# A change to a kernel

A Trainium2 kernel in raw Bass. Each change is traced through the code before it is run; then its result is given, and at the end why.

## The inputs

From the reference program:

~~~python
D_MODEL = 1024
BATCH = 1
SEQ = 1024
DEPTH = 1
DEC_BATCH = 1
DEC_SEQ = 512
PAST_LEN = 128
D_MIX = D_MODEL
HEAD_DIM = 64
CONV_W = 3 * D_MIX // 8
FOURIER_W = D_MIX // 4
SGU_W = D_MIX - CONV_W - FOURIER_W
CONV_HEADS = CONV_W // HEAD_DIM
FOURIER_GROUPS = FOURIER_W // HEAD_DIM
SGU_HEADS = SGU_W // HEAD_DIM
CONV_K = 3
CHUNK = 128
IN_W = 3 * CONV_W + FOURIER_W + 2 * SGU_W
SPLITS = (CONV_W, 2 * CONV_W, 3 * CONV_W, 3 * CONV_W + FOURIER_W, 3 * CONV_W + FOURIER_W + SGU_W)
N_EXPERTS = 16
CAPACITY_FACTOR = 2
D_EXPERT = D_MODEL
N_MOD = 6
EPS = 1e-6
kernel_name = 'hybrid_parallel_conv_fourier_sgu_ec_moe_encoder'
_drawn_inputs = setup_inputs
def setup_inputs(seed: int = 0) -> dict:
    key = jax.random.key(seed)
    ks = jax.random.split(key, 24)
    nrm = jax.random.normal
    f32 = jnp.float32
    return {
        'x_prompt': nrm(ks[0], (BATCH, SEQ, D_MODEL), f32),
        'x_sample': nrm(ks[1], (DEC_BATCH, DEC_SEQ, D_MODEL), f32),
        'c_prompt': nrm(ks[2], (BATCH, D_MODEL), f32),
        'c_sample': nrm(ks[3], (DEC_BATCH, D_MODEL), f32),
        'w_ada': nrm(ks[4], (DEPTH, D_MODEL, N_MOD * D_MODEL), f32) * (0.5 * D_MODEL ** -0.5),
        'b_ada': nrm(ks[5], (DEPTH, N_MOD * D_MODEL), f32) * 0.02,
        'g_mix': 1.0 + 0.02 * nrm(ks[6], (DEPTH, D_MODEL), f32),
        'w_in': nrm(ks[7], (DEPTH, D_MODEL, IN_W), f32) * D_MODEL ** -0.5,
        'conv_w': nrm(ks[8], (DEPTH, CONV_K, CONV_W), f32) * CONV_K ** -0.5,
        'g_sgu': 1.0 + 0.02 * nrm(ks[9], (DEPTH, SGU_W), f32),
        'w_spatial': nrm(ks[10], (DEPTH, SGU_HEADS, CHUNK, CHUNK), f32) * CHUNK ** -0.5,
        'b_spatial': 1.0 + 0.02 * nrm(ks[11], (DEPTH, SGU_HEADS, CHUNK), f32),
        'g_grp': 1.0 + 0.02 * nrm(ks[12], (DEPTH, D_MIX), f32),
        'w_out': nrm(ks[13], (DEPTH, D_MIX, D_MODEL), f32) * D_MIX ** -0.5,
        'g_ffn': 1.0 + 0.02 * nrm(ks[14], (DEPTH, D_MODEL), f32),
        'w_router': nrm(ks[15], (DEPTH, D_MODEL, N_EXPERTS), f32) * D_MODEL ** -0.5,
        'w_gate': nrm(ks[16], (DEPTH, N_EXPERTS, D_MODEL, D_EXPERT), f32) * D_MODEL ** -0.5,
        'w_up': nrm(ks[17], (DEPTH, N_EXPERTS, D_MODEL, D_EXPERT), f32) * D_MODEL ** -0.5,
        'w_down': nrm(ks[18], (DEPTH, N_EXPERTS, D_EXPERT, D_MODEL), f32) * D_EXPERT ** -0.5,
        'g_final': 1.0 + 0.02 * nrm(ks[19], (D_MODEL,), f32),
    }
def setup_inputs(seed=0):
    import zlib
    import numpy as np
    out = dict(_drawn_inputs(seed))
    spreads = {}
    factors = {'g_mix': 5.952,
     'g_sgu': 8.0,
     'b_spatial': 8.0,
     'g_grp': 8.0,
     'g_ffn': 8.0,
     'g_final': 2.829}
    for name, (base, spread) in spreads.items():
        noise = np.random.default_rng([zlib.crc32(name.encode()), seed]).standard_normal(out[name].shape)
        drawn = base * np.exp(spread * noise) if base else spread * noise
        out[name] = __import__('jax').numpy.asarray(drawn.astype(out[name].dtype))
    for name, factor in factors.items():
        out[name] = (out[name] * factor).astype(out[name].dtype)
    return out
~~~

## The kernel

This version passes the check below. Parts that the changes do not touch are left out, as marked.

~~~python
import itertools
import numpy as np
import concourse.bass as bass
from concourse import mybir
P = 128
D = 1024
KB = D // P
W = (1024, 512)
BASE = (0, W[0])
TOK = sum(W)
NT = TOK // P
GT = 4
# ... lines 13 to 22 left out
NE = 16
CAP_P, CAP_S = 2 * W[0] // NE, 2 * W[1] // NE
CAP = CAP_P + CAP_S
# ... lines 26 to 31 stand in the diff
RAW = 4
SPL = 6
FIRST_F = 4
FB = D // P
FIN_ORDER = tuple(range(T0[1], NT)) + tuple(range(TL[0]))
# ... lines 37 to 47 left out
BLOCKS = (range(0, 3), range(3, 5), range(5, 8))
# ... lines 49 to 54 left out
FIRST = (("zf", 0), ("zf", 1))
AB_JOBS = (2, 1)
WO_AHEAD = {("zb", 0): 5, ("zb", 1): 6, ("zc", 2): 7, ("za", 2): 1, ("zb", 2): 2}
def z_steps(s):
    order = ["zf0", "zf1", "zv0", "zv1", "ab0", "vt0", "zv2", "vt1", "zu0", "vt2", "zu1", "zu2", "zc0", "sv0", "za0", "zb0",
             "zc1", "za1", "ssq2", "zb1", "zc2", "za2", "zb2"]
    out, blocks, ada = [], 0, 0
    for name in order:
        step = (name[:-1], int(name[-1]))
# ... lines 64 to 73 stand in the diff
    for s in range(2):
        for kind, i in z_steps(s):
            if kind == "ada":
                out.append(("ada", i))
# ... lines 78 to 86 left out
def bank_events():
    events = []
    def opened(*key):
        events.append(("open", key))
# ... lines 91 to 99 left out
        for half in range(2):
# ... lines 101 to 124 left out
    for s in range(2):
# ... lines 126 to 187 left out
        if s == 0:
            for kind, i in FIRST:
                opened(kind, 1, i, 0)
            x_blocks(1, 0, 4, KB)
            for kind, i in FIRST:
                filled(kind, 1, i, 0)
# ... lines 194 to 199 stand in the diff
    job("lg", 1, 3)
    job("lt", 1, 3)
# ... lines 202 to 209 stand in the diff
    return (j + 4) % SPL
def drainer_of(key):
    name = key[0]
    if name in ("adam", "mod", "ada"):
# ... lines 214 to 220 left out
    if name == "ab":
        return "dve" if key[3] else "act"
# ... lines 223 to 230 stand in the diff
    for n, (what, key) in enumerate(events):
        if what == "fill":
            left[home[key]] = n + (LATE_V if key[:3] == ("zv", 0, 1) else 0)
            now_open.discard(home[key])
        elif what == "close":
            b = home[key]
            left[b], user[b] = n, before[key]
            now_open.discard(b)
        elif key[0] == "xe":
            home[key], before[key] = key[1], user.get(key[1])
            user[key[1]] = key
            now_open.add(key[1])
        elif key in ADA_HALF:
            home[key] = 7
# ... lines 245 to 251 stand in the diff
    return home, before
def dft_constants():
# ... lines 254 to 273 left out
def encoder_kernel(nc, a, y_p, y_s):
    K = 1024
    base = (nc.sbuf_base + 63) // 64 * 64
    def at(name, offset, shape, dt=F32):
        return nc.alloc_sbuf_tensor_at(name, [P] + shape, dt, offset=base + int(offset))
# ... lines 279 to 284 left out
    brow_r = at("brow_r", 76 * K, [N_ADA, AW])
    brow_m = at("brow_m", 80 * K, [2, AW])
    stage_m = at("stage_m", 82 * K, [2, AW])
    stage_r = at("stage_r", 80 * K, [2, AW])
# ... lines 289 to 303 left out
    SQ = [pair(f"SQ{k}_", o, lambda w: [w]) for k, o in enumerate(((164, 166), (176, 172), (156, 162)))]
    sqt = [pair(f"sqt{k}_", o, lambda w: [w]) for k, o in enumerate(((160, 164), (180, 174), (160, 164)))]
# ... lines 306 to 311 stand in the diff
    gffn_b = at("gffn_b", 92 * K, [D])
    h2T = at("h2T", 180 * K, [KB, P])
# ... lines 314 to 327 left out
    xe = at("xe", 32 * K, [2, D])
# ... lines 329 to 345 left out
    gtf_b = at("gtf_b", 184 * K, [2, D])
# ... lines 347 to 361 left out
    silw = small("silw", [KB, 32])
# ... lines 363 to 366 left out
    silc = small("silc", [16])
# ... lines 368 to 397 left out
    ps = nc.alloc_psum_tensor("ps", [P, 8, GW], F32)
    mod_d = nc.dram_tensor("mod_d", [2, 6 * D], F32).ap()
# ... lines 400 to 403 left out
    def sems(*names):
        return [sem(n) for n in names]
# ... lines 406 to 409 left out
    home, before = bank_plan(events)
# ... lines 411 to 422 left out
    def wait_filled(eng, *key):
        eng.wait_ge(bank_filled, index[key] + 1)
    def wait_drained(eng, *key):
        eng.wait_ge(drained[drainer[key]], nth[key])
    def bank(*key):
        return ps[:, home[key], :]
# ... lines 429 to 434 left out
    stream = weight_stream()
    raw_n = {c: n for n, c in enumerate(stream)}
    split_n = {c: n for n, c in enumerate(c for c in stream if c[0] in ("wi", "wo"))}
    ring = [c for c in stream if c[0] == "wi"]
    ring_n = {c: n for n, c in enumerate(ring)}
    first_s = min(n for n, c in enumerate(ring) if c[1] == 1)
    splits = list(split_n)
    ws_in = [sem(f"ws_in{i}") for i in range(RS)]
    ws_hi, ws_lo, ada_used, folded = sems("ws_hi", "ws_lo", "ada_used", "folded")
# ... lines 444 to 446 left out
    def wait_used(eng, c):
        wait_filled(eng, c[2], c[1], c[3], NG[c[1]] - 1)
    def split_may_go(c, ahead):
        if ahead[0] == "wo":
# ... lines 451 to 456 stand in the diff
    def wait_h2t_free(eng, s, t):
        if T0[s] + t:
            wait_filled(eng, "lg", *((s, t - 1) if t else (s - 1, TL[s - 1] - 1)))
    def wait_lgt_free(eng, s, t):
        if T0[s] + t:
            wait_filled(eng, "lt", *((s, t - 1) if t else (s - 1, TL[s - 1] - 1)))
    rows_in, small_in, wsp_in, bsp_in = sems("rows_in", "small_in", "wsp_in", "bsp_in")
# ... lines 464 to 470 stand in the diff
    raw_in = [sem(f"raw_in{i}") for i in range(RAW)]
    gfin_in, fin_in, fin_out = sem("gfin_in"), [sem(f"fin_in{i}") for i in range(NT)], sems("fin_out_prompt", "fin_out_sample")
    xe_in, scattered, late_rounds = sems("xe_in", "scattered", "late_rounds")
    sp_tick, pool_tick = sems("sp_tick", "pool_tick")
    dve_step, act_step = sems("dve_step", "act_step")
    ones_set, silw_zero, silc_ready, silw_ready = sems("ones_set", "silw_zero", "silc_ready", "silw_ready")
    ssx_ready, ssx_by_dve, std_x, xn_ready = sems("ssx_ready", "ssx_by_dve", "std_x", "xn_ready")
    gsm_ready, ht_mod, hT_hi, hT_lo = sems("gsm_ready", "ht_mod", "hT_hi", "hT_lo")
    var_v, std_v, v_ready, conv_done = sems("var_v", "std_v", "v_ready", "conv_done")
    y_hi, y_lo, sq_done, sq_added, std_y, rsy_ready = sems("y_hi", "y_lo", "sq_done", "sq_added", "std_y", "rsy_ready")
    gsf_ready, x2_ready, ss2_ready, std_2, h2_ready, h2_first, x2_first, half_sum = sems(
        "gsf_ready", "x2_ready", "ss2_ready", "std_2", "h2_ready", "h2_first", "x2_first", "half_sum")
    sel_ready, wrt_in, exp_in, exp_out, aff_ready, topk_ready, routed = sems(
        "sel_ready", "wrt_in", "exp_in", "exp_out", "aff_ready", "topk_ready", "routed")
    w_hi, w_split = sems("w_hi", "w_split")
    t_filled, t_hi, t_lo = sems("t_filled", "t_hi", "t_lo")
    gu_filled, lo_copied, gu_summed = sems("gu_filled", "lo_copied", "gu_summed")
    silu_done, hid_done, hid_hi, hid_lo = sems("silu_done", "hid_done", "hid_hi", "hid_lo")
    d_used, ysl_copied, ye_sum, ye_ready, ye_free = sems("d_used", "ysl_copied", "ye_sum", "ye_ready", "ye_free")
    gate_cur, idx_cur, first_rows, prompt_in, prompt_hi, prompt_lo = sems(
        "gate_cur", "idx_cur", "first_rows", "prompt_in", "prompt_hi", "prompt_lo")
    ssf_ready, rsf_ready, fin_ready, mean_ready = sems("ssf_ready", "rsf_ready", "fin_ready", "mean_ready")
    first_filled, first_cols, first_lo, first_silu, first_done, first_hi, first_copied, first_part = sems(
        "first_filled", "first_cols", "first_lo", "first_silu", "first_done", "first_hi",
        "first_copied", "first_part")
    accg_in, sample_sum, prompt_sum, ssr_ready, sample_rows, prompt_rows, rows_out = sems(
# ... lines 497 to 505 left out
    w_in, w_ada, w_out = a["w_in"][0], a["w_ada"][0], a["w_out"][0]
# ... lines 507 to 513 left out
    def load_chunk(eng, e, j):
# ... lines 515 to 521 left out
        eng.dma_start(dst, src).then_inc(raw_in[j % RAW], 16)
    with nc.Block() as block:
        @block.sync
        def _(sp):
            def load_stream(n):
                c = stream[n]
                if n >= RS:
                    last = stream[n - RS]
                    if last[0] == "dft":
                        wait_filled(sp, ("even", "odd")[last[2]], last[1], 1)
                    elif last[0] == "ada":
                        if last[1] % KB == KB - 1:
                            wait_filled(sp, "ada", last[1] // KB)
                        else:
                            sp.wait_ge(ada_used, last[1] + 1 - last[1] // KB)
                    else:
                        sp.wait_ge(ws_lo, split_n[last] + 1)
# ... lines 539 to 552 left out
                sp.dma_start(slot, src).then_inc(ws_in[n % RS], 16)
            def load_x(s, g):
                sp.dma_start(xg[s][:, g, :, :], x_of[s][GW * g:GW * (g + 1), :].rearrange("(t p) d -> p t d", p=P)
# ... lines 556 to 561 stand in the diff
                while n_next[0] < stop:
                    load_stream(n_next[0])
                    n_next[0] += 1
            load_x(0, 0)
            stream_until(stream[len(FIRST)])
            for n in range(2 * KB):
                half, k = n // KB, n % KB
                if n == KB:
                    load_x(0, 1)
                    stream_until(stream[len(FIRST) + 1])
                src = w_ada[P * k:P * (k + 1), 0:2 * D].rearrange("p (a h n) -> p a h n", a=2, h=2)[:, :, half, :]
                sp.dma_start(ada_w[:, k // GT, half, k % GT, :].rearrange("p (a n) -> p a n", a=2), src
                             ).then_inc(ada_in[n], 16)
# ... lines 575 to 580 stand in the diff
                sp.wait_ge(sq_done, KB * (s + 1))
                load_xr(T0[s])
                load_xr(T0[s] + 1)
                sp.dma_start(gffn_b[:, :], a["g_ffn"].to_broadcast([P, D])).then_inc(ffn_in, 16)
                wait_filled(sp, "ssq", s, 1)
                sp.dma_start(gsf_b[:, :], mod_d[s:s + 1, 4 * D:5 * D].to_broadcast([P, D])).then_inc(ffn_in, 16)
                if s == 0:
                    for n in range(RS):
                        load_stream(n_next[0])
                        n_next[0] += 1
# ... lines 591 to 596 stand in the diff
                        wait_filled(sp, "out", 0, GT - 1, 1, 1)
                        load_x(1, 0)
                    if s == 0 and t == TL[0] - 1:
# ... lines 600 to 614 stand in the diff
                    sp.sem_inc(sp_tick, 1)
                    if j < N_CH - RAW:
                        load_chunk(sp, e, j + RAW)
                    else:
                        load_chunk(sp, e + 1, j + RAW - N_CH)
            def load_fin(n):
                tt = FIN_ORDER[n]
                sp.dma_start(fin[n][:, :], acc_d[P * tt:P * (tt + 1), :]).then_inc(fin_in[n], 16)
            def store_fin(n):
                tt = FIN_ORDER[n]
                sp.wait_ge(fin_ready, n + 1)
                sp.dma_start(out_rows(tt), fin[n][:, :]).then_inc(fin_out[seq_of[tt]], 16)
            def wait_split(j):
                sp.wait_ge(w_split, (NE - 1) * N_CH + j + 1)
            for j in range(N_CH - RAW):
# ... lines 630 to 634 left out
                if j == 4:
                    sp.wait_ge(ye_free, NE)
                    sp.wait_ge(t_filled, NE * 4)
# ... lines 638 to 652 left out
            sp.wait_ge(gu_filled, NE * FB)
# ... lines 654 to 660 left out
            for s in range(2):
                sp.wait_ge(fin_out[s], 16 * TL[s])
            sp.wait_ge(rows_out, 32)
        @block.gpsimd
        def _(pool):
# ... lines 666 to 668 left out
            pool.memset(silw[:, :, :], 0.0).then_inc(silw_zero, 1)
            pool.memset(brow_m[:, :, :], 0.0).then_inc(brow_zero, 1)
            pool.memset(brow_r[:, :, :], 0.0).then_inc(brow_zero, 1)
# ... lines 672 to 691 stand in the diff
                                 ).then_inc(idx_cur, 1)
                pool.wait_ge(idx_cur, copies)
                pool.sem_inc(pool_tick, 1)
                pool.indirect_dma_start(xe[:, 0, :], None, h2_d, bass.IndirectOffsetOnAxis(ap=icur[:, 0:1], axis=0)
                                        ).then_inc(xe_in, 16)
                pool.indirect_dma_start(xe[:, 1, 0:D // 2], None, h2_half,
# ... lines 698 to 713 left out
            pool.wait_ge(ws_lo, len(splits))
            wait_filled(pool, "odd", 1, 1)
            for i in range(GT):
                pool.wait_ge(h2_out[i], 16 * TL[0] // GT)
            pool.tensor_copy(icur[:, 0:1], rowg[:, 0, 0:1]).then_inc(idx_cur, 1)
# ... lines 719 to 724 stand in the diff
                pool.wait_ge(w_hi, j + 1)
                pool.tensor_tensor(wlo[:, slot_at(j), cols], raw[:, j, cols], whi[:, slot_at(j), cols].bitcast(F32),
                                   ALU.subtract).then_inc(w_split if j < 3 else first_part, 1)
            for i in range(2):
                pool.wait_ge(x2_out[i], 16 * NT // 2)
            for i in range(GT):
                pool.wait_ge(h2_out[i], 16 * NT // GT)
            pool.nop().then_inc(ye_free, 1)
            pool.wait_ge(first_rows, 1)
            pool.indirect_dma_start(xe[:, 1, 0:D // 2], None, h2_half,
                                    bass.IndirectOffsetOnAxis(ap=icur[:, 1:2], axis=0)).then_inc(xe_in, 16)
            pool.wait_ge(t_lo, 4)
            for n in range(2):
# ... lines 738 to 743 stand in the diff
                gather(e + 1, e * 2 + 2)
                scatter(e, e * 2 + 3)
# ... lines 746 to 774 left out
        def _(act):
# ... lines 776 to 781 left out
            def drain(ins, *key):
                assert drainer[key] == "act"
                ins.then_inc(drained["act"], 1)
            def split_hi(c):
                n = raw_n[c]
                act.wait_ge(ws_in[n % RS], 16 * (n // RS + 1))
# ... lines 788 to 803 left out
                act.activation(dst, wraw[:, n % RS, :], ACT.Copy).then_inc(ws_hi, 1)
# ... lines 805 to 808 left out
            def split_next(n=1):
                for _ in range(n):
                    split_hi(splits[n_split[0]])
# ... lines 812 to 818 left out
                          ).then_inc(rows_in, 16)
            wait_drained(act, "vec")
# ... lines 821 to 827 stand in the diff
                tt = T0[s] + GT * g
# ... lines 829 to 846 left out
            def hT_drains(s, g, pairs):
                act.wait_ge(gsm_ready, 2 if pairs.stop <= 2 else 4)
                cols = slice(GW * g, GW * (g + 1))
                for i in pairs:
# ... lines 851 to 860 left out
                    drain(act.activation(hT[s][:, 0, 2 * i, cols], tmp, ACT.Copy), "hT", s, g, 2 * i)
                    act.wait_ge(ht_mod, n + 1)
                    act.activation(hT[s][:, 0, 2 * i + 1, cols], ht_d[s][n % 2][:, :], ACT.Copy).then_inc(hT_hi, 1)
# ... lines 864 to 887 left out
            def mixers(s):
# ... lines 889 to 892 left out
                for g in range(NG[s]):
                    cols = slice(GW * g, GW * (g + 1))
                    for kind, i in FIRST:
                        wait_filled(act, kind, s, i, g)
                        drain(act.activation(zfT[s][:, i, cols], bank(kind, s, i, g), ACT.Copy), kind, s, i, g)
                for n, (kind, i) in enumerate(z_steps(s)):
# ... lines 899 to 907 left out
                    for g in range(NG[s]):
                        cols = slice(GW * g, GW * (g + 1))
                        if kind == "zc":
# ... lines 911 to 913 left out
                            drain(act.activation(zca[s][:, cols], bank("zc", s, i, g), ACT.Copy), "zc", s, i, g)
# ... lines 915 to 930 left out
                    if kind == "ab":
                        if s:
                            act.wait_ge(h2_ready, T0[1])
                        for par in range(2):
# ... lines 935 to 937 left out
                            drain(act.activation(out, bank("ab", s, par, 0), ACT.Copy), "ab", s, par, 0)
# ... lines 939 to 954 left out
            def y_split_hi(s, blocks):
                for b in blocks:
                    act.activation(Yhl[s][:, :, b, 0, :], Y[s][:, b, :].rearrange("p (g n) -> p g n", n=GW), ACT.Copy,
                                   scale=VT[:, V_GGRP + b:V_GGRP + b + 1]).then_inc(y_hi, 1)
            def mixers_end(s):
# ... lines 960 to 966 left out
                y_split_hi(s, range(3))
# ... lines 968 to 974 stand in the diff
                                         bank("even", s, fb)[:, 0:half].rearrange("p (q k) -> p q k", q=2), ACT.Copy),
                          "even", s, fb)
                w_out_hi(1)
                for fb in range(2):
                    wait_drained(act, "odd", s, fb)
# ... lines 980 to 992 left out
            def last_squares():
                tt = NT - 1
                for n, ready in enumerate((x2_first, x2_ready)):
                    cols = slice(GW * n, GW * (n + 1))
                    act.wait_ge(ready, 1 if n == 0 else NT)
# ... lines 998 to 1004 left out
                act.wait_ge(ss2_ready, NT)
                act.activation(rs2[:, tt:tt + 1], ssh[:, 1:2], ACT.Sqrt, bias=ss2[:, tt:tt + 1], scale=1.0 / D
                               ).then_inc(std_2, 1)
            def lg_drain(s, t):
                wait_filled(act, "lg", s, t)
                wait_lgt_free(act, s, t)
                drain(act.activation(lgT[:, :], bank("lg", s, t)[:, 0:P], ACT.Copy), "lg", s, t)
            def split(e, j, free=None):
# ... lines 1013 to 1015 left out
                act.activation(whi[:, slot_at(j), :], raw[:, j % RAW, :], ACT.Copy).then_inc(w_hi, 1)
            def prompt_tokens_hi():
                for k in range(4):
                    act.wait_ge(prompt_in, k + 1)
                    act.activation(xT[:, k:k + 5:4, 0:CAP_P], first_of(k, 0, CAP_P), ACT.Copy).then_inc(prompt_hi, 1)
            def residual(s):
                act.wait_ge(ones_set, 2)
                for t in range(TL[s]):
# ... lines 1024 to 1026 left out
                    for h in range(2) if tt < NT - 1 else ():
# ... lines 1028 to 1033 left out
                        drain(act.activation(x2[:, tt % 2, GW * h:GW * (h + 1)], bank("out", s, t, NORMS[0], h), ACT.Copy,
# ... lines 1035 to 1094 left out
            def first_sample_lo(i):
                act.wait_ge(gu_filled, 2 * i + 2)
                act.activation(sl[0:CAP_S, i, :], ps[CAP_S:2 * CAP_S, 2 + i, :], ACT.Copy).then_inc(lo_copied, 2)
# ... lines 1098 to 1100 left out
            def first_half():
# ... lines 1102 to 1106 left out
                act.activation(xs1[:, :, 0:CAP_S], sample_of(range(KB)), ACT.Copy).then_inc(t_hi, 4)
# ... lines 1108 to 1120 left out
            def tokens_hi(e):
                for k in range(4):
                    act.wait_ge(t_filled, e * 4 + (k + 1))
                    act.activation(xT[:, k:k + 5:4, 0:CAP],
                                   ps[:, k, 0:2 * CAP].rearrange("p (a n) -> p a n", a=2), ACT.Copy).then_inc(t_hi, 1)
            def hidden_hi(e, f):
                act.wait_ge(hid_done, e * FB + (f + 1))
                act.activation(hid[:, f, 0:CAP], hidf[:, f % 2, :], ACT.Copy).then_inc(hid_hi, 1)
# ... lines 1129 to 1137 left out
            def sample_low(free):
                act.wait_ge(*free)
                act.activation(ysl[0:CAP_S, :].rearrange("p (a n) -> p a n", a=2), ps[CAP_S:2 * CAP_S, 6:8, :],
                               ACT.Copy).then_inc(ysl_copied, 1)
            def expert(e, last=False, first=0):
                for f in range(first, FB):
                    b = 2 * (f % 2)
                    act.wait_ge(gu_filled, e * FB + (f + 1))
                    act.activation(gu_l[:, f % 2, :, :], ps[:, b:b + 2, CAP:2 * CAP], ACT.Copy).then_inc(lo_copied, 1)
# ... lines 1147 to 1178 left out
            for i in range(2):
                act.wait_ge(x2_out[i], 16 * NT // 2)
            for i in range(GT):
                act.wait_ge(h2_out[i], 16 * NT // GT)
# ... lines 1183 to 1191 left out
        def _(pe):
            order = [0]
            def open_bank(*key):
                assert events[order[0]] == ("open", key), (key, events[order[0]])
                order[0] += 1
                if before[key]:
                    wait_drained(pe, *before[key])
                return bank(*key)
# ... lines 1200 to 1206 left out
            def keep_clock(n, *key):
                for _ in range(n):
                    pe.transpose(bank(*key)[:, 0:P], ident[:, :], ident[:, :])
            def mm(out, lhsT, rhs, start, stop):
                return pe.matmul(out, lhsT, rhs, start=start, stop=stop, skip_group_check=True)
# ... lines 1212 to 1223 left out
            def mod_columns(half):
                open_bank("mod", half)
                wait_drained(pe, "adam", half)
# ... lines 1227 to 1230 left out
            def ada(c):
                n, k = c // KB, c % KB
                if k == 0:
                    open_bank("ada", n)
                at_n = raw_n["ada", c]
                pe.wait_ge(ws_in[at_n % RS], 16 * (at_n // RS + 1))
                for j in range(4):
                    ins = mm(ada_bank("ada", n)[32 * j:32 * (j + 1), :], silw[:, k, :],
                             wraw[:, at_n % RS, AW * j:AW * (j + 1)], k == 0, k == KB - 1)
                    if j < 3:
                        continue
                    if k < KB - 1:
# ... lines 1243 to 1248 stand in the diff
                    out = open_bank("hT", s, g, b)
                    for t in range(GT):
# ... lines 1251 to 1256 left out
            def z_first(s, g, i):
                if i == 0:
                    for kind, b in FIRST:
                        open_bank(kind, s, b, g)
                if i == 0:
                    for kind, b in FIRST:
                        pe.wait_ge(ws_lo, split_n["wi", s, kind, b] + 1)
# ... lines 1264 to 1287 left out
            def w_in_block(s, kind, i):
                c = ("wi", s, kind, i)
                out = [open_bank(kind, s, i, g) for g in range(NG[s])]
                pe.wait_ge(ws_lo, split_n[c] + 1)
# ... lines 1292 to 1375 left out
            def sequence_dft(s):
                quarter = W[s] // 4
                for par, name in enumerate(("even", "odd")):
# ... lines 1379 to 1382 left out
                    pe.wait_ge(ws_in[n % RS], 16 * (n // RS + 1))
# ... lines 1384 to 1395 left out
            def w_out_tile(s, t):
                tile = slice(P * (t % GT), P * (t % GT + 1))
                for k in NORMS:
# ... lines 1399 to 1403 left out
                    blocks = BLOCKS[k]
                    out = [open_bank("out", s, t, k, h) for h in range(2)]
                    if t == 0 and s == 0:
                        pe.wait_ge(ws_lo, max(split_n["wo", b] for b in blocks) + 1)
# ... lines 1408 to 1457 left out
            def first_tokens():
                for k in range(4):
# ... lines 1460 to 1464 left out
                    tr.then_inc(prompt_in, 1)
# ... lines 1466 to 1518 left out
                            x_blocks(1, 0, 2 * i + 4, 2 * i + 6)
# ... lines 1520 to 1526 stand in the diff
            affinity_rows(1)
            def sample_tokens():
                pe.wait_ge(xe_in, 32)
                for k in range(4):
                    pe.transpose(sample_of(range(k, k + 5, 4)), xe[:, 1, P * k:P * (k + 1)], ident[:, :]).then_inc(t_filled, 1)
# ... lines 1532 to 1539 left out
            def first_low(j):
                pe.wait_ge(w_split, j + 1)
                for k in range(KB):
                    ins = mm(first_out(j), xT[:, k, 0:CAP_P], wlo[:, slot_at(j), CW * k:CW * (k + 1)], False,
# ... lines 1544 to 1546 left out
            def first_sample(j):
                for k in range(KB):
                    for part in (whi, wlo):
                        ins = mm(ps[:, 2 + j // 2, CW * (j % 2):CW * (j % 2 + 1)], xs1[:, k, :],
                                 part[:, slot_at(j), CW * k:CW * (k + 1)], j % 2 == k == 0 and part is whi,
                                 j % 2 == 1 and k == KB - 1 and part is wlo)
# ... lines 1553 to 1560 stand in the diff
            for j in range(1, 4):
                first_high(j)
# ... lines 1563 to 1571 stand in the diff
                    for i in range(2):
                        cols = slice(P * (k + 4 * i), P * (k + 4 * i + 1))
                        pe.transpose(ps[:, k, CAP * i:CAP * i + CAP_P], xe[:, 0, cols], ident[:, :])
                    both = ps[:, k, 0:2 * CAP].rearrange("p (a n) -> p a n", a=2)[:, :, CAP_P:CAP]
                    pe.transpose(both, xe[:, 1, P * k:P * (k + 1)], ident[:, :]).then_inc(t_filled, 1)
            def product(out, slot, f):
                for k in range(KB):
# ... lines 1579 to 1582 left out
                    mm = pe.matmul(out[:, 0:2 * CAP], whi[:, slot, w], xT[:, k, :], start=k == 0, stop=k == KB - 1,
# ... lines 1584 to 1588 left out
            def down(e, k):
                for f in (2 * k, 2 * k + 1):
                    part = slice(0, CAP_P), slice(2 * CAP - CAP_P, 2 * CAP)
# ... lines 1592 to 1600 left out
                    for n in range(2):
                        w = slice(D * (f % 2) + GW * n, D * (f % 2) + GW * (n + 1))
                        pe.matmul(ps[:, 6 + n, :], both, whi[:, slot_at(8 + k), w], start=start, stop=False)
                        mm = pe.matmul(ps[:, 6 + n, :], both, wlo[:, slot_at(8 + k), w], start=False, stop=stop)
                mm.then_inc(d_used, 1)
# ... lines 1606 to 1637 left out
            def first_half():
                pe.wait_ge(hid_done, FIRST_F)
                for f in range(FIRST_F):
# ... lines 1641 to 1652 stand in the diff
                ins.then_inc(first_cols, 1)
            def expert(e, last=False, first=0):
# ... lines 1655 to 1694 left out
        def _(dve):
# ... lines 1696 to 1703 left out
            def split_lo(c):
                dve.wait_ge(ws_hi, split_n[c] + 1)
                pair_of = wo[:, c[1], :, :] if c[0] == "wo" else slot_of(c)
                dve.tensor_tensor(pair_of[:, 1, :], wraw[:, raw_n[c] % RS, :], pair_of[:, 0, :].bitcast(F32),
                                  ALU.subtract).then_inc(ws_lo, 1)
# ... lines 1709 to 1724 left out
            def ada_drain(n):
                cols = stage_r[:, n % 2, :]
                wait_filled(dve, "ada", n)
                if n >= 2:
                    dve.wait_ge(mod_out[n % 2], 32)
                drain(dve.tensor_tensor(cols, ada_bank("ada", n), brow_r[:, n, :], ALU.add), "ada", n)
# ... lines 1731 to 1920 left out
                    drain(dve.tensor_tensor(e, e, o, ALU.subtract), "odd", s, fb)
# ... lines 1922 to 1988 left out
            def residual(s):
                dve.wait_ge(gtm_in, 16 * (s + 1))
                for t in range(TL[s]):
# ... lines 1992 to 2025 left out
                    if t == 0:
                        dve.wait_ge(ffn_in, 48 * (s + 1))
# ... lines 2028 to 2133 left out
            def mod_drain(half):
                dve.wait_ge(brow_in, 16 * 6)
                wait_filled(dve, "adam", half)
                drain(dve.tensor_tensor(stage_m[:, half, :], ada_bank("adam", half), brow_m[:, half, :], ALU.add),
# ... lines 2138 to 2144 stand in the diff
                    dve.scalar_tensor_tensor(out=gsm[:, s, half, :, :], in0=modT[:, half, :, 2:4, s], scalar=1.0,
                                             in1=gmix, op0=ALU.add, op1=ALU.mult).then_inc(gsm_ready, 1)
                dve.wait_ge(gsm_ready, 2 * half + 2)
            x_norm(0, 0)
            split_next(len(FIRST))
# ... lines 2150 to 2206 left out
            def outputs(e):
# ... lines 2208 to 2212 left out
                for n in range(2):
                    cols = slice(GW * n, GW * (n + 1))
                    dve.scalar_tensor_tensor(out=ye[:, 0, cols], in0=ps[:, 4 + n, :], scalar=gcur[:, 0:1],
                                             in1=gtf_b[:, 0, cols], op0=ALU.mult, op1=ALU.mult).then_inc(ye_ready, 1)
# ... lines 2217 to 2266 left out
            def last_outputs():
                e = NE - 1
                y = yel[0:CAP_S, 1, :]
                def prompt_half(n):
                    cols = slice(GW * n, GW * (n + 1))
                    dve.wait_ge(d_used, NE * 4 - 2 + n)
                    dve.scalar_tensor_tensor(out=yel[:, 0, cols], in0=ps[:, 4 + n, :], scalar=gcur[:, 0:1],
                                             in1=gtf_b[:, 0, cols], op0=ALU.mult, op1=ALU.mult).then_inc(ye_ready, 1)
# ... lines 2275 to 2320 left out
            dve.wait_ge(hid_hi, FIRST_F)
            dve.tensor_tensor(hid[:, 0:FIRST_F, CAP + CAP_S:2 * CAP], bank("cols", 0).rearrange("p (f n) -> p f n", f=FIRST_F),
# ... lines 2323 to 2328 stand in the diff
                first_sample_hidden(i)
            split(0, 7)
            dve.wait_ge(first_hi, 1)
            dve.tensor_tensor(hid[:, 0:FIRST_F, CAP:CAP + CAP_S],
                              bank("cols", 1)[:, 0:FIRST_F * CAP_S].rearrange("p (f n) -> p f n", f=FIRST_F),
                              hid[:, 0:FIRST_F, CAP_P:CAP].bitcast(F32), ALU.subtract).then_inc(hid_lo, 2 * FIRST_F)
            dve.wait_ge(gtf_in, 32)
# ... lines 2336 to 2340 left out
_INS = ["x_prompt", "x_sample", "c_prompt", "c_sample", "w_ada", "b_ada", "g_mix", "w_in", "conv_w", "g_sgu",
# ... lines 2342 to 2356 left out
~~~

## The check

Each version is built for the chip and then run in the instruction-level simulator with its race detector on. The run must end, and the outputs must be finite and agree with the reference within bounds. A version can fail by a data race, a semaphore race, a deadlock, NaN or inf, wrong values, a read of memory that it has not written, or a refusal by the build. The simulator fills memory that was never written with NaN and refuses most reads of bytes that still belong to an earlier tile.

## Change 1, to the kernel above

~~~diff
--- before.py
+++ after.py
@@ -26,6 +26,7 @@
 CAPS = (CAP_P, CAP_S)
 AW = 256
 N_ADA = 4
+N_EARLY_ADA = 3
 RS, SR = 3, 4
 CW = 256
 N_CH = 12
@@ -64,10 +65,10 @@
         out.append(step)
         if step[0] in COL:
             blocks += 1
-            for _ in range(2 if s == 0 and blocks >= len(FIRST) else 0):
+            for _ in range(2 if s == 0 and blocks >= len(FIRST) and ada < N_EARLY_ADA * KB else 0):
                 out.append(("ada", ada))
                 ada += 1
-    assert s or ada == N_ADA * KB
+    assert s or ada == N_EARLY_ADA * KB
     return out
 def weight_stream():
     out = []
@@ -194,6 +195,7 @@
     job("lt", 1, 1)
     job("lg", 1, 2)
     job("lt", 1, 2)
+    opened("cols", 1)
     for k in range(GT):
         opened("xe", k)
     router_blocks(1, 3)
@@ -202,8 +204,7 @@
     for g in range(NG[1]):
         job("aff", 1, g)
     opened("xe", GT)
-    for n in range(2):
-        opened("cols", n)
+    opened("cols", 0)
     job("idx", 1)
     return events
 def slot_at(j):
@@ -223,8 +224,7 @@
     if name == "out":
         return "act" if key[3] == NORMS[0] and key[1:3] != (1, TL[1] - 1) else "dve"
     return "act" if name in ("zc", "zf", "zu", "zv", "vt", "lg", "even") else "dve"
-ADA_HALF = {("adam", 0): 0, ("mod", 0): 1, ("adam", 1): 0, ("mod", 1): 1, ("ada", 0): 0, ("ada", 1): 1, ("ada", 2): 0,
-            ("ada", 3): 1}
+ADA_HALF = {("adam", 0): 0, ("mod", 0): 1, ("adam", 1): 0, ("mod", 1): 1, ("ada", 0): 0, ("ada", 1): 1, ("ada", 2): 0}
 def bank_plan(events):
     home, before, user, now_open, left = {}, {}, {}, set(), {b: -1 for b in range(8)}
     last_ada = max(n for n, (what, key) in enumerate(events) if key in ADA_HALF)
@@ -245,7 +245,8 @@
             before[key] = user.get(7)
             user[7] = key
         else:
-            b = min((b for b in range(8) if b not in now_open and (b < 7 or n > last_ada)), key=lambda b: left[b])
+            b = min((b for b in range(5 if key == ("cols", 1) else 0, 8) if b not in now_open and (b < 7 or n > last_ada)),
+                    key=lambda b: left[b])
             home[key], before[key] = b, user.get(b)
             user[b] = key
             now_open.add(b)
@@ -306,6 +307,8 @@
     wraw = at("wraw", 184 * K, [RS, D])
     svt = at("svt", 196 * K, [GW])
     rows = at("rows", 196 * K, [P])
+    gstage = at("gstage", 196 * K, [AW])
+    brow_g = at("brow_g", 197 * K, [AW])
     gtm_b = at("gtm_b", 164 * K, [D])
     shf_b = at("shf_b", 168 * K, [D])
     gsf_b = at("gsf_b", 172 * K, [D])
@@ -451,6 +454,10 @@
             return raw_n[ahead] <= raw_n[c] + 1
         early = ring_n[ahead] < ring_n[c] + SR and ahead[1] == c[1]
         return early and all(x[0] != "ada" for x in stream[raw_n[c]:raw_n[ahead] - RS + 1])
+    LATE_ADA = N_EARLY_ADA * (KB - 1)
+    def wait_late(eng, m):
+        loads = len(range(1 + m % 2, len(stream), RS)) + m // 2 + 1
+        eng.wait_ge(ws_in[1 + m % 2], 16 * loads)
     HT_PAIRS = [(0, g, half * 2 + i) for half in range(2) for g in range(NG[0]) for i in range(2)]
     HT_PAIRS += [(1, 0, i) for i in range(KB // 2)]
     pair_n = {p: n for n, p in enumerate(HT_PAIRS)}
@@ -464,7 +471,7 @@
     brow_in, brow_zero = sems("brow_in", "brow_zero")
     ada_in = [sem(f"ada_in{i}") for i in range(2 * KB)]
     x_in = [sem(f"x_in{i}") for i in range(3)]
-    gtm_in, ffn_in, gtf_in = sems("gtm_in", "ffn_in", "gtf_in")
+    gtm_in, ffn_in, gtf_in, gtf_staged = sems("gtm_in", "ffn_in", "gtf_in", "gtf_staged")
     mod_out = [sem(f"mod_out{i}") for i in range(2)]
     xr_in = [sem(f"xr_in{i}") for i in range(2)]
     x2_out, h2_out = [sem(f"x2_out{i}") for i in range(2)], [sem(f"h2_out{i}") for i in range(GT)]
@@ -556,6 +563,10 @@
                              ).then_inc(x_in[2 * s + g], 16)
             def load_xr(tt):
                 sp.dma_start(xr[:, tt % 2, :], x_rows(tt)).then_inc(xr_in[tt % 2], 16)
+            def load_late(m):
+                if m >= 2:
+                    sp.wait_ge(ada_used, LATE_ADA + m - 1)
+                sp.dma_start(wraw[:, 1 + m % 2, :], w_ada[P * m:P * (m + 1), 5 * D:6 * D]).then_inc(ws_in[1 + m % 2], 16)
             n_next = [0]
             def stream_until(c):
                 stop = len(stream) if c is None else raw_n[c]
@@ -575,6 +586,8 @@
             for s in range(2):
                 stream_until(None if s else ring[first_s])
                 wait_filled(sp, "ssq", s, 0)
+                for i in range(2):
+                    sp.wait_ge(mod_out[i], 32 * (2 - i))
                 for col, dst, arrived in ((2 * D, gtm_b, gtm_in), (3 * D, shf_b, ffn_in)):
                     sp.dma_start(dst[:, :], mod_d[s:s + 1, col:col + D].to_broadcast([P, D])).then_inc(arrived, 16)
                 sp.wait_ge(y_lo, KB * (s + 1))
@@ -591,6 +604,10 @@
                 else:
                     for j in range(RAW):
                         load_chunk(sp, 0, j)
+                    sp.wait_ge(ws_lo, len(splits))
+                    wait_filled(sp, "odd", 1, 1)
+                    load_late(0)
+                    load_late(1)
                 for t in range(TL[s]):
                     tt = T0[s] + t
                     if s == 0 and t == GT - 1:
@@ -600,15 +617,16 @@
                         for n in range(RS):
                             load_stream(n_next[0])
                             n_next[0] += 1
+                    if tt == NT - 1:
+                        load_late(2)
+                        load_late(3)
                     sp.wait_ge(h2_ready, tt + 1)
                     sp.dma_start(acc_d[P * tt:P * (tt + 1), :], x2[:, tt % 2, :]).then_inc(x2_out[tt % 2], 16)
                     sp.dma_start(h2_d[P * tt:P * (tt + 1), :], h2[:, tt % GT, :]).then_inc(h2_out[tt % GT], 16)
                     if t + 2 < TL[s]:
                         load_xr(tt + 2)
-            sp.wait_ge(prompt_in, 4)
-            for s2 in range(2):
-                sp.dma_start(gtf_b[:, s2, :], mod_d[s2:s2 + 1, 5 * D:6 * D].to_broadcast([P, D])
-                             ).then_inc(gtf_in, 16)
+            for m in range(4, KB):
+                load_late(m)
             with sp.Fori(0, NE - 1) as e:
                 for j in range(N_CH):
                     sp.wait_ge(w_split, e * N_CH + (j + 1))
@@ -672,20 +690,20 @@
             pool.wait_ge(brow_zero, 2)
             for s in range(2):
                 for q in range(2):
-                    pool.dma_start(brow_m[2 * 32 * q + s:2 * 32 * q + 64:32, :, :],
+                    pool.dma_start(brow_m[2 * 32 * q + NE + s:2 * 32 * q + 64:32, :, :],
                                    a["b_ada"][0, D * q:D * (q + 1)].rearrange("(h c n) -> c h n", h=2, c=2)
                                    ).then_inc(brow_in, 16)
-                pool.dma_start(brow_r[s:P:32, :, :], a["b_ada"][0, 2 * D:6 * D].rearrange("(m j n) -> j m n", j=4, n=AW)
+                pool.dma_start(brow_r[NE + s:P:32, :, :], a["b_ada"][0, 2 * D:6 * D].rearrange("(m j n) -> j m n", j=4, n=AW)
                                ).then_inc(brow_in, 16)
             for h in range(N_SGU):
                 pool.dma_start(bsp[HD * (h % 2):HD * (h % 2) + HD, h // 2, :],
                                a["b_spatial"][0, h:h + 1, :].to_broadcast([HD, P])).then_inc(bsp_in, 16)
-            for j in range(N_ADA):
+            for j in range(N_EARLY_ADA):
                 wait_drained(pool, "ada", j)
                 for s in range(2):
                     pool.dma_start(mod_d[s, D * (2 + j):D * (3 + j)].rearrange("(j n) -> j n", j=4),
-                                   stage_r[s:P:32, j % 2, :]).then_inc(mod_out[j % 2], 16)
-            wait_filled(pool, "ada", N_ADA - 1)
+                                   stage_r[NE + s:P:32, j % 2, :]).then_inc(mod_out[j % 2], 16)
+            wait_filled(pool, "ada", N_EARLY_ADA - 1)
             pool.dma_start(silw[:, :, 0:NE], a["w_router"][0].rearrange("(k p) n -> p k n", p=P)).then_inc(wrt_in, 16)
             def gather(e, copies):
                 pool.tensor_copy(icur[:, :], rowg[:, :, bass.ds(e, 1)].rearrange("p a b -> p (a b)")
@@ -719,6 +737,11 @@
             pool.wait_ge(idx_cur, 1)
             pool.indirect_dma_start(xp[:, :], None, h2_d[0:W[0], :],
                                     bass.IndirectOffsetOnAxis(ap=icur[:, 0:1], axis=0)).then_inc(xe_in, 16)
+            pool.memset(brow_g[:, :], 0.0).then_inc(brow_zero, 1)
+            pool.wait_ge(brow_zero, 3)
+            for s in range(2):
+                pool.dma_start(brow_g[NE + s:P:32, :], a["b_ada"][0, 5 * D:6 * D].rearrange("(j n) -> j n", j=4)
+                               ).then_inc(brow_in, 16)
             pool.wait_ge(aff_ready, 2)
             for j in range(1, 4):
                 cols = slice(0, KB * CW if j < 3 else KB * CW // 2)
@@ -738,6 +761,12 @@
                 first = CAP * n + CAP_P
                 pool.tensor_copy(xT[:, :, first:first + CAP_S], xs1[:, :, CAP_S * n:CAP_S * (n + 1)].bitcast(F32)
                                  ).then_inc(first_copied, 1)
+            pool.wait_ge(gtf_staged, 1)
+            for s in range(2):
+                pool.dma_start(mod_d[s, 5 * D:6 * D].rearrange("(j n) -> j n", j=4), gstage[NE + s:P:32, :]).then_inc(mod_out[1], 16)
+            pool.wait_ge(mod_out[1], 64)
+            for s in range(2):
+                pool.dma_start(gtf_b[:, s, :], mod_d[s:s + 1, 5 * D:6 * D].to_broadcast([P, D])).then_inc(gtf_in, 16)
             pool.wait_ge(routed, 7)
             with pool.Fori(0, NE - 1) as e:
                 pool.wait_ge(t_filled, e * 4 + 4)
@@ -821,7 +850,7 @@
             act.activation(silc[:, :], VT[:, V_C:V_C + 16], ACT.Silu).then_inc(silc_ready, 1)
             act.wait_ge(silc_ready, 1)
             act.wait_ge(silw_zero, 1)
-            act.activation(silw[:, :, 0:2], silc[:, :].rearrange("p (s k) -> p k s", s=2), ACT.Copy
+            act.activation(silw[:, :, NE:NE + 2], silc[:, :].rearrange("p (s k) -> p k s", s=2), ACT.Copy
                            ).then_inc(silw_ready, 1)
             n_square = [0]
             def x_squares(s, g, first, end):
@@ -968,7 +997,7 @@
                 squares(s, 0, (2,))
                 if s == 0:
                     for i in range(2):
-                        act.wait_ge(mod_out[i], 32 * N_ADA // 2)
+                        act.wait_ge(mod_out[i], 32 * (2 - i))
                 for fb in range(2):
                     wait_filled(act, "even", s, fb)
                     drain(act.activation(Y[s][:, 3 + fb, half:2 * half].rearrange("p (k q) -> p q k", q=2),
@@ -1243,6 +1272,13 @@
                         ins.then_inc(ada_used, 1)
                     else:
                         fill(ins, "ada", n)
+            def late_ada(part):
+                for m in part:
+                    wait_late(pe, m)
+                    for j in range(4):
+                        ins = mm(bank("cols", 1)[32 * j:32 * (j + 1), AW:2 * AW], silw[:, m, :],
+                                 wraw[:, 1 + m % 2, AW * j:AW * (j + 1)], m == 0, m == KB - 1)
+                    ins.then_inc(ada_used, 1)
             def x_blocks(s, g, first, end):
                 pe.wait_ge(xn_ready, T0[s] + GT * (g + 1))
                 for b in range(first, end):
@@ -1520,7 +1556,10 @@
             router_tokens(1, 1)
             router_logits(1, 2)
             router_tokens(1, 2)
+            open_bank("cols", 1)
+            late_ada(range(0, 2))
             first_tokens()
+            late_ada(range(2, 4))
             router_blocks(1, 3)
             router_logits(1, 3)
             router_tokens(1, 3)
@@ -1553,8 +1592,8 @@
                 if j % 2:
                     ins.then_inc(gu_filled, 2)
             open_bank("xe", GT)
-            for n in range(2):
-                open_bank("cols", n)
+            open_bank("cols", 0)
+            late_ada(range(4, 6))
             pe.wait_ge(prompt_lo, 4)
             first_high(0)
             first_low(0)
@@ -1563,9 +1602,10 @@
             for j in range(1, 3):
                 first_low(j)
             index_columns(1)
-            keep_clock(16, "cols", 1)
+            late_ada(range(6, 8))
+            keep_clock(6, "xe", 2)
             first_low(3)
-            keep_clock(8, "cols", 1)
+            keep_clock(8, "xe", 2)
             def tokens(e):
                 pe.wait_ge(xe_in, e * 32 + 32)
                 for k in range(4):
@@ -1641,12 +1681,13 @@
                     ins = pe.transpose(bank("cols", 0)[:, P * f:P * (f + 1)], hid1[:, f // 2, P * (f % 2):P * (f % 2 + 1)],
                                        ident[:, :])
                 ins.then_inc(first_cols, 1)
-                keep_clock(8, "cols", 1)
+                keep_clock(8, "xe", 2)
                 pe.wait_ge(t_lo, 4)
                 for j in range(4):
                     first_sample(j)
             def first_sample_columns():
                 pe.wait_ge(first_done, 2)
+                pe.wait_ge(gtf_staged, 1)
                 for f in range(FIRST_F):
                     ins = pe.transpose(bank("cols", 1)[:, CAP_S * f:CAP_S * (f + 1)],
                                        hids[0:CAP_S, f // 2, P * (f % 2):P * (f % 2 + 1)], ident[0:CAP_S, 0:CAP_S])
@@ -2138,7 +2179,7 @@
                       "adam", half)
                 wait_filled(dve, "mod", half)
                 drain(dve.tensor_copy(modT[:, half, :, :, :], ada_bank("mod", half).rearrange(
-                    "p (m j n) -> p m j n", m=2, j=4)[:, :, :, 0:2]), "mod", half)
+                    "p (m j n) -> p m j n", m=2, j=4)[:, :, :, NE:NE + 2]), "mod", half)
                 wait_drained(dve, "mod", half)
                 for s in range(2):
                     gmix = VT[:, V_GMIX + 4 * half:V_GMIX + 4 * half + 4].rearrange("p (c m) -> p m c", c=2)
@@ -2323,6 +2364,9 @@
                               hid[:, 0:FIRST_F, 0:CAP_P].bitcast(F32), ALU.subtract).then_inc(first_lo, 1)
             split(0, 5)
             first_sample_sum(0)
+            dve.wait_ge(ada_used, LATE_ADA + KB)
+            dve.wait_ge(brow_in, 16 * 8)
+            dve.tensor_tensor(gstage[:, :], bank("cols", 1)[:, AW:2 * AW], brow_g[:, :], ALU.add).then_inc(gtf_staged, 1)
             split(0, 6)
             first_sample_sum(1)
             for i in range(2):
~~~

### Trace

1. Hunks in order.
- `N_EARLY_ADA = 3`; `z_steps(0)` emits 24 `ada` steps instead of 32.
- `bank_events`: `("cols", 1)` opens after `lt 1,2`; only `("cols", 0)` opens after `xe GT`.
- `ADA_HALF` loses `("ada", 3)`; the plan restricts `("cols", 1)` to banks 5 to 7.
- New SBUF `gstage` (196K) and `brow_g` (197K), 1 KiB each, over `svt` and `rows`.
- `LATE_ADA`, `wait_late`, and semaphore `gtf_staged`.
- SP: `load_late` into `wraw` slots 1 and 2 on `ws_in[1]`, `ws_in[2]`; extra `mod_out` waits; the `prompt_in` wait and `gtf_b` loads go.
- Pool: bias and mod rows move from `s` to `NE + s`; three early stores; `brow_g` fill; late store and `gtf_b` loads.
- ACT: `silw` columns move to 16 and 17; `mod_out` waits are 64 and 32.
- PE: `late_ada` in four pieces; `keep_clock` goes to `xe 2`; a `gtf_staged` wait.
- DVE: `modT` reads columns `NE:NE + 2`; the `gstage` add.

2. Counts of early `ada`. Blocks 2 to 13 of the seventeen projection blocks carry two each: 12 × 2 = 24 = 3 × 8, so the assertion holds. Blocks 14 to 17 carry none. The same generator feeds the stream. Each n gives 7 `ada_used` increments plus one fill, so 21 = `LATE_ADA`.

3. Rows. `silw` is `[KB, 32]`, zeroed, and columns 16 and 17 take `silc` after `silw_zero`. The output row in quadrant j is 32j + 16 + s. `brow_r[NE + s:P:32]` names 16+s, 48+s, 80+s, 112+s: four rows for j = 4. `brow_m[64q + 16 + s : 64q + 64 : 32]` names two rows for c = 2. The stores use `NE + s` too. `modT` takes `NE:NE + 2` of each 32. These agree.

4. Does the router load destroy the late operand? It writes `silw[:, :, 0:NE]`, columns 0 to 15, after `ada 2` is filled. The late product therefore has finite router products in rows 0 to 15 of each quadrant, and no store reads them. The printed accesses do not overlap columns 16 and 17. The late matmuls read the router columns too; the router logits on PE come earlier, but their `wrt_in` wait is left out.

5. `mod_out`. Stores j = 0, 2 give `mod_out[0]` = 64, and j = 1 gives `mod_out[1]` = 32. The waits `32 * (2 - i)` are 64 and 32. `shf_b` at 3D is j = 1 and `gsf_b` at 4D is j = 2; both are covered. The late pair brings `mod_out[1]` to 64, and Pool waits for 64 before it reads `mod_d`. Can the late pair meet SP's wait for 32 at s = 1? No: that wait precedes `load_late(0)`, on which `gtf_staged` depends.

6. `brow_in`. Six early DMAs give 96 and two late ones 128 = 16 * 8. The late ones follow Pool's waits for drained `ada`, which DVE does after `mod_drain`'s wait for 96. `brow_zero` reaches 3 before the DMAs into `brow_g`.

7. Late slots. SP waits `ws_lo, len(splits)` and `odd 1,1`: these cover every split reader and the last DFT reader of `wraw`. For m = 0, `wait_late` adds one load to the number of stream entries with n % 3 = 1; for m = 7, four loads on slot 2. `load_late(2)` waits 21 + 1 = 22, after late product 0, the last reader of slot 1. `load_late(7)` waits 27, after product 5. One load per semaphore is in flight, so the Trainium skill's DMA page warning on shared semaphores does not apply.

8. Does SP block someone? At tt = 11 it needs `ada_used` 22 and 23. PE does products 0 and 1 after `router_tokens(1, 2)`, which need tile 10. Tiles 8, 9 and 10 were stored in earlier trips and `load_xr(11)` was issued at tt = 9. No printed wait of PE's path needs tile 11's store. Product 2 follows `first_tokens`, which needs the prompt gather; of the `h2_out` stores Pool needs only the prompt ones, stored before. Then m = 4 to 7 follow products 2 to 5. Between products 5 and 6 PE uses `first_high` and `first_low` for j ≤ 2, whose four chunks SP loaded before the late loads; the Fori's chunks are not needed there. The loop closes.

9. Banks. `cols 1` opens at one of banks 5 to 7, while `xe 0` to `3` take 0 to 3 and `xe 4` takes 4. `router_blocks(1, 3)`, `lg`, `lt` and `aff` then have bank 4 and two others. The final set is 0 to 4 plus `cols 1`, `cols 0`, `idx`: eight. PE opens in the event order: `cols 1`, `xe 0..3`, later `xe GT`, `cols 0`. Each open waits for `before`. Bank 7 opens to the planner earlier, after `ada 2`, with `user[7]` = `ada 2`, whose drain is waited for.

10. Accumulation in `cols 1`, columns 256 to 511. Each quadrant gets `start` once, at m = 0. By the PSUM page of the Trainium skill, a start clears the bits of bank × quadrant, so any transpose or start into this bank between the pieces would break the sum. The printed `keep_clock` calls moved to `xe 2`; `first_sample_columns` writes this bank only after `gtf_staged`. The sum survives, and DVE reads it with no PE write near: it waits 21 + 8 = 29.

11. Does `keep_clock` on bank 2 destroy anything? The prompt tokens there are read by ACT and DVE, and PE waits `prompt_lo, 4` first. `first_sample(0)` writes bank 2 with a start after the last `keep_clock`. `sample_of` takes all 8 × 64 = 512 columns, one bank, and `xe GT` exists as its own bank, though the definition is left out. `first_out` is left out as well; four pieces of 256 columns fill two banks, and banks 0 and 1 fit, but the printed lines do not prove it.

12. `gtf_b` at 184K to 192K covers slot 1. Pool loads it after `gtf_staged`, after all late products. The removed `prompt_in` wait guarded `xp`; PE issued the prompt transposes before product 2, and matmuls complete in order, so 29 on `ada_used` covers them. If `xp` lay in slot 1 or 2, `load_late` could clobber it; its address is left out. The use of slots 1 and 2 only, never 0, is consistent with `xp` at 184K.

13. `gstage` and `brow_g` against `svt`. `wraw` ends at 184 + 12 = 196K exactly. The `brow_g` memset follows Pool's waits on all splits and on `odd 1,1`, which come after the mixers of s = 1. The last `svt` reader is in left-out lines, as would be any other tenants of 196K in the expert phase.

14. Tail order. DVE adds after `first_sample_sum(0)`, which needs `first_sample`, after all late products on PE. `first_sample_columns` waits `gtf_staged`; DVE reaches it without those columns. Pool waits `gtf_staged` after `first_copied`; DVE's path to the add needs nothing printed that Pool does later. Consumers still wait `gtf_in, 32`, and two DMAs supply it.

15. Splitting ahead at s = 0. With no `ada` after block 13, `split_may_go` permits ring entries earlier in the last blocks. The ring bound `ring_n[c] + SR` is untouched, and s = 1 already runs without `ada`. For `wo` the rule is distance 1 in the stream; placement is left out.

16. Weighing. No printed count, row or bank disagrees. The riskiest new access is the late load into `wraw` slots under the DFT and split readers, closed by `wait_filled(sp, "odd", 1, 1)` with `sp.wait_ge(ws_lo, len(splits))`. The remaining exposure is unseen aliases (`xp`, `svt`, `first_out`), where a race would be the failure. The forecast is a pass.

Verdict before the run: it passes the check (chance of passing: 77 in 100).

### Result

The version passed the check. It also gave the right result on a Trainium2 chip.

## Why change 1 passed

A near version failed with a data race:

~~~text
RaceCondition: Single-core race (core 0)
READ(mod_d) without proper synchronization with prior op WRITE(mod_d) that updates mod_out1 to 16, but this READ only waited on mod_out1 >= 0. Both are SDMA packets (numbered per (queue, engine) ring, over the whole run, in the order their producers registered them): prior is packets on SWDGE queue 0 (qPoolDynamic) engines 8,9,10,11 (#14 on engine 0); current is packets on HWDGE queue of SP (qSPDynamicHW) engines 0,1,2,3,4,5,6,7,8,9,10,11,12,13,14,15 (#70 on engine 0): different DMA queues, and nothing but a waited semaphore orders packets across queues. Remedy: wait the earlier DMA's semaphor [cut]
[cut]
~~~

From that version to this one (the hunks that bear on the fault; 5 others are left out):

~~~diff
--- before.py
+++ after.py
@@ -587,4 +587,6 @@
                 stream_until(None if s else ring[first_s])
                 wait_filled(sp, "ssq", s, 0)
+                for i in range(2):
+                    sp.wait_ge(mod_out[i], 32 * (2 - i))
                 for col, dst, arrived in ((2 * D, gtm_b, gtm_in), (3 * D, shf_b, ffn_in)):
                     sp.dma_start(dst[:, :], mod_d[s:s + 1, col:col + D].to_broadcast([P, D])).then_inc(arrived, 16)
~~~

The place most easily broken is SP's read of `mod_d` for `shf_b` at `3 * D`. Pool stores that row at j = 1: two DMAs, so `mod_out[1]` reaches 32. SP's printed wait before the read is `wait_filled(sp, "ssq", s, 0)`, which says nothing itself about those stores. ACT's own `mod_out` wait in `mixers_end` helps only work behind it.

In the kernel before the change, `ada_drain(3)` ran `dve.wait_ge(mod_out[n % 2], 32)` on `mod_out[1]`. The order could reach SP through DVE's later work; that chain is likely, since its lines are left out. With `N_EARLY_ADA = 3` that drain is gone. `ada_drain(2)` still waits on `mod_out[0]`.

The near version shows this: the write "updates mod_out1 to 16" and the read "only waited on mod_out1 >= 0". The pair is likely the first j = 1 store and the `shf_b` load at s = 0. The present version adds `sp.wait_ge(mod_out[i], 32 * (2 - i))`: 64 for j = 0 and 2, 32 for j = 1, both full totals of the early stores. The late stores on `mod_out[1]` come only after `gtf_staged`, so they cannot fill that count. The rule, that only a waited semaphore orders packets across queues, comes from the message; the Trainium skill's DMA page agrees.

The trace in hindsight. Step 5 decided it: it recounted 64 and 32 correctly and saw that the late stores cannot meet SP's wait. It did not say that removing `ada 3` also removed DVE's wait on `mod_out[1]`, which is why SP's wait became necessary, and step 16 named another access as riskiest.

One side statement is false. Step 8 says "`first_high` and `first_low` for j ≤ 2"; `for j in range(1, 4): first_high(j)` runs to j = 3 before `late_ada(range(6, 8))`. Only `first_low` stops at 2. The four loaded chunks cover both.

Steps 9, 11, 12, 13 and 15 rested partly on left-out lines. The pass settles the doubts on `xp`, `svt` and `first_out` for the simulated run; the chip run separately gave the right result.

To carry over. When a change drops the last trip of a staged loop, list the waits that trip made for buffer reuse, and check whether a DMA read on another queue relied on one of them for the data it loads.
